# A change to a kernel

A Trainium2 kernel in raw Bass. Each change is traced through the code before it is run; then its result is given, and at the end why.

## The inputs

From the reference program:

~~~python
D_MODEL = 1024
BATCH = 1
SEQ = 512
DEPTH = 1
DEC_BATCH = 1
DEC_SEQ = 1024
PAST_LEN = 128
GRID_W = 64
HEAD_DIM = 64
N_Q_HEADS = 8
N_KV_HEADS = 2
Q_PER_KV = N_Q_HEADS // N_KV_HEADS
ATTN_WIDTH = N_Q_HEADS * HEAD_DIM
KV_WIDTH = N_KV_HEADS * HEAD_DIM
POOL_WINDOWS = (2, 4, 8, 16)
N_POOL_GROUPS = len(POOL_WINDOWS)
POOL_WIDTH = D_MODEL - ATTN_WIDTH
POOL_GROUP_DIM = POOL_WIDTH // N_POOL_GROUPS
MIX_WIDTH = ATTN_WIDTH + POOL_WIDTH
IN_WIDTH = ATTN_WIDTH + 2 * KV_WIDTH + POOL_WIDTH
D_FF = 4 * D_MODEL
Q_BLOCK = 128
ROPE_THETA = 10000.0
EPS = 1e-6
kernel_name = "hymba_attn_pool_encoder"
_drawn_inputs = setup_inputs
def setup_inputs(seed: int = 0) -> dict:
    key = jax.random.key(seed)
    ks = jax.random.split(key, 13)
    f32 = jnp.float32
    def nrm(k, shape, scale):
        return jax.random.normal(k, shape, f32) * scale
    return {
        "x_prompt": nrm(ks[0], (BATCH, SEQ, D_MODEL), 1.0),
        "x_sample": nrm(ks[1], (DEC_BATCH, DEC_SEQ, D_MODEL), 1.0),
        "norm1_g": 1.0 + nrm(ks[2], (DEPTH, D_MODEL), 0.05),
        "w_in": nrm(ks[3], (DEPTH, D_MODEL, IN_WIDTH), D_MODEL ** -0.5),
        "q_norm_g": 1.0 + nrm(ks[4], (DEPTH, HEAD_DIM), 0.05),
        "k_norm_g": 1.0 + nrm(ks[5], (DEPTH, HEAD_DIM), 0.05),
        "w_pool": nrm(ks[6], (DEPTH, N_POOL_GROUPS, POOL_GROUP_DIM, POOL_GROUP_DIM), POOL_GROUP_DIM ** -0.5),
        "pool_scale": 1.0 + nrm(ks[7], (DEPTH, POOL_WIDTH), 0.1),
        "w_out": nrm(ks[8], (DEPTH, MIX_WIDTH, D_MODEL), MIX_WIDTH ** -0.5),
        "norm2_g": 1.0 + nrm(ks[9], (DEPTH, D_MODEL), 0.05),
        "w_up": nrm(ks[10], (DEPTH, D_MODEL, D_FF), D_MODEL ** -0.5),
        "w_down": nrm(ks[11], (DEPTH, D_FF, D_MODEL), D_FF ** -0.5),
    }
def setup_inputs(seed=0):
    import zlib
    import numpy as np
    out = dict(_drawn_inputs(seed))
    spreads = {}
    factors = {'q_norm_g': 8.0, 'k_norm_g': 8.0}
    for name, (base, spread) in spreads.items():
        noise = np.random.default_rng([zlib.crc32(name.encode()), seed]).standard_normal(out[name].shape)
        drawn = base * np.exp(spread * noise) if base else spread * noise
        out[name] = __import__('jax').numpy.asarray(drawn.astype(out[name].dtype))
    for name, factor in factors.items():
        out[name] = (out[name] * factor).astype(out[name].dtype)
    return out
~~~

## The kernel

This version passes the check below. Parts that the changes do not touch are left out, as marked.

~~~python
from contextlib import ExitStack
import numpy as np
import concourse.bass as bass
from concourse import mybir
ALU = mybir.AluOpType
ACT = mybir.ActivationFunctionType
AX = mybir.AxisListType
F32 = mybir.dt.float32
F32R = mybir.dt.float32r
P = 128
D = 1024
KT = D // P
HEAD = 64
NQ, NKV = 8, 2
NQK = NQ + NKV
ATT = NQ * HEAD
QKW = NQK * HEAD
QKVW = ATT + 2 * NKV * HEAD
# ... lines 19 to 22 left out
T = SEQ_P + SEQ_S
TT = T // P
NB = T // 512
FF = 4 * D
FC = 256
FT = FC // P
# ... lines 29 to 35 left out
SEQS = ((0, SEQ_P), (SEQ_P, SEQ_S))
UP0 = (0, SEQ_P + 2 * PAD)
UPW = T + 4 * PAD
def hybrid_layer(nc, x, g1, w_in, gqk, w_pool, pool_scale, w_out, g2, w_up, w_down,
                 ident_d, rope_d, edge_d, y):
    with ExitStack() as ctx:
# ... lines 42 to 51 left out
        ssqk = at("ssqk", 864, [NQK])
        rsqk = at("rsqk", 928, [NQK])
# ... lines 54 to 58 left out
        msqk = at("msqk", 1184, [NQK])
        epsx = at("epsx", 1248, [1])
        epsqk = at("epsqk", 1280, [NQK])
# ... lines 62 to 73 left out
        R = X + 24576 + 4 * GROUPS * UPW
# ... lines 75 to 77 left out
        S = R + 43008
# ... lines 79 to 115 left out
        wdhi = at("wdhi", R2 + 49152, [FT, D], F32R)
        wdlo = at("wdlo", R2 + 57344, [FT, D], F32R)
        hid_hi = at("hid_hi", C, [3, FT, 512], F32R)
        hid_lo = at("hid_lo", C + 12288, [3, FT, 512], F32R)
# ... lines 120 to 122 left out
        wdraw = at("wdraw", C + 49152, [FT, D])
# ... lines 124 to 150 left out
        u_done = sem("u_done")
        u_saved = sem("u_saved")
        qk_copied = sem("qk_copied")
        qk_squared = sem("qk_squared")
        v_hi = sem("v_hi")
        v_lo = sem("v_lo")
        qk_summed = sem("qk_summed")
        msqk_done = sem("msqk_done")
        rsqk_done = sem("rsqk_done")
        qn_done = sem("qn_done")
        qg_done = sem("qg_done")
        cos_done = sem("cos_done")
        sin_done = sem("sin_done")
        rope_done = sem("rope_done")
        qkT_done = sem("qkT_done")
        qkT_saved = sem("qkT_saved")
# ... lines 167 to 203 left out
        x2_done = sem("x2_done")
# ... lines 205 to 208 left out
        xs2_done = sem("xs2_done")
        xT2_done = sem("xT2_done")
        h2_hi = sem("h2_hi")
        h2_lo = sem("h2_lo")
        y_in = [sem(f"y_in{b}") for b in range(NB)]
        wu_in = sem("wu_in")
        wd_in = sem("wd_in")
        wu_hi = sem("wu_hi")
        wu_lo = sem("wu_lo")
        wd_hi = sem("wd_hi")
        wd_lo = sem("wd_lo")
        up_done = sem("up_done")
        relu_done = sem("relu_done")
        sq_done = sem("sq_done")
        hid_hi_done = sem("hid_hi_done")
        hid_lo_done = sem("hid_lo_done")
# ... lines 225 to 230 stand in the diff
            def __init__(self, n):
                self.n = n
                self.start, self.len = SEQS[n]
                self.per = 1 if n == 0 else 4
                self.tiles = 1024 // self.len
                self.halves = 2 if n == 0 else 1
                self.kts = self.len // P
            def job(self, pair, idx):
                return NQ // 2 * self.n + pair * self.per + idx
            def turn(self, pair, idx, k):
# ... lines 241 to 292 left out
        def unit_columns(m):
            g, b = m // NB, m % NB
# ... lines 295 to 299 left out
        def _(sp):
# ... lines 301 to 310 left out
                if k == 4:
                    load_x(2, 0)
            for k in (0, KT // 2):
                sp.dma_start(wraw[:, k:k + KT // 2, QKVW:],
                             w_in[k * P:(k + KT // 2) * P, QKVW:].rearrange("(k p) n -> p k n", p=P)
                             ).then_inc(w_u_in[k // (KT // 2)], 16)
            load_x(3, 1)
            sp.dma_start(gqkb[:], gqk.partition_broadcast(P)).then_inc(gqk_in, 16)
            sp.dma_start(rope[:, 0], rope_d[0]).then_inc(rope_in[0], 16)
            sp.dma_start(rope[:, 1], rope_d[1]).then_inc(rope_in[1], 16)
            sp.dma_start(edge[:], edge_d).then_inc(pool_in, 16)
# ... lines 322 to 328 stand in the diff
                for i in range(2):
                    load_x(h * 2 + i, i)
                    load_rope(h * 2 + i - 2, i)
            load_rope(TT - 2, 0)
            load_rope(TT - 1, 1)
            def double_k(seg, kv):
                a, b = kv * 64, (1 - kv) * 64
                for ready, kx in ((k_hi, KA[seg]), (k_lo, KB[seg])):
                    sp.wait_ge(ready, seg * NKV + kv + 1)
                    sp.dma_start(kx[b:b + 64, kv].bitcast(F32), kx[a:a + 64, kv].bitcast(F32)
# ... lines 339 to 346 stand in the diff
            def move_out(s, pair, idx, half):
                n = s.out(pair, idx, half)
                a, b = half * 64, (1 - half) * 64
                sp.wait_ge(o_copied, n + 1)
                sp.dma_start(o_part[a:a + 64], o_full[b:b + 64, half]).then_inc(o_moved[half], 16)
            for pair in range(NQ // 2):
                if pair < NKV:
                    double_k(1, pair)
                for half in range(2):
                    move_out(seqs[0], pair, 0, half)
# ... lines 357 to 360 left out
                if idx == 2:
                    sp.wait_ge(s_done, seqs[1].group(NQ // 2, 0, 0))
                    sp.dma_start(woraw[:, 4:], wo[:, 4:]).then_inc(wo_in[1], 16)
                move_out(seqs[1], NQ // 2 - 1, idx, idx % 2)
            sp.dma_start(g2b[:], g2.partition_broadcast(P)).then_inc(g2_in, 16)
            sp.wait_ge(wo_hi, KT)
            sp.wait_ge(wo_lo, KT)
            for i in range(2):
                sp.dma_start(x2in[:, i], x[i * P:(i + 1) * P]).then_inc(x2_in[i], 16)
            sp.dma_start(wuraw[:], w_up[0]).then_inc(wu_in, 16)
# ... lines 371 to 391 stand in the diff
            reload(1)
            reload(2)
            with sp.Fori(1, NCH) as c:
                sp.wait_ge(wu_hi, c)
                sp.wait_ge(wu_lo, c)
                sp.dma_start(wuraw[:], w_up[bass.ds(c, 1)].rearrange("a p k f -> (a p) k f")).then_inc(wu_in, 16)
                sp.wait_ge(wd_hi, c)
                sp.wait_ge(wd_lo, c)
                sp.dma_start(wdraw[:], w_down[bass.ds(c * FC, FC)].rearrange("(f p) n -> p f n", p=P)
                             ).then_inc(wd_in, 16)
            for b in range(NB - 1):
                sp.wait_ge(acc_done, (NCH - 1) * TT + 4 * (b + 1))
                sp.dma_start(y[b * 512:(b + 1) * 512].rearrange("(t p) n -> p t n", p=P),
                             yacc[:, 4 * b:4 * b + 4]).then_inc(y_out, 16)
            for t in range(TT - 4, TT):
                sp.wait_ge(acc_done, (NCH - 1) * TT + t + 1)
                sp.dma_start(y[t * P:(t + 1) * P], yacc[:, t]).then_inc(y_out, 16)
# ... lines 409 to 414 stand in the diff
                return pe.matmul(out, w_lo, m_hi, start=False, stop=stop)
            def transpose_x(t):
                pe.wait_ge(xs_done, t + 1)
                pe.wait_ge(hT_lo, t)
                for k in range(KT):
                    mm = pe.transpose(psw[:, k * P:(k + 1) * P], xs[:, k * P:(k + 1) * P], ident[:])
                mm.then_inc(xT_done, 1)
# ... lines 422 to 431 stand in the diff
                        mm = three(out, hThi[buf][:, k, tok:tok + P], hTlo[buf][:, k, tok:tok + P],
# ... lines 433 to 439 stand in the diff
                    c0 = QKVW + g * P
                    for k in range(KT):
                        mm = three(ps[:, 4 + g // 2, (g % 2) * 256:(g % 2) * 256 + 256],
                                   wihi[:, k, c0:c0 + P], wilo[:, k, c0:c0 + P],
# ... lines 444 to 451 stand in the diff
                mm.then_inc(qkT_done, 1)
            def project_block(n, last):
                for i in range(4):
                    t = n * 4 + i
                    project_qkv(t, i)
                    if not (last and i >= 2):
                        transpose_x(t + 2)
                    if i % 2:
                        def between(g):
                            if g == 2:
# ... lines 462 to 485 left out
            def transpose_p(s, pair, idx, k):
# ... lines 487 to 491 left out
                for qt in range(4):
                    u, c0 = (qt, 0) if s.n else (2 * half + qt // 2, (qt % 2) * 512)
                    c0 += (k % s.kts) * P
                    mm = pe.transpose(ps[:, 4 + k % 3, qt * P:(qt + 1) * P],
                                      prob[s.parity(pair, idx)][:, u, c0:c0 + P], ident[:])
# ... lines 497 to 525 left out
                        parts = [scores, values] if (k + 1) % s.kts else [values, scores]
                        for part in parts:
                            if part is values:
                                values(s, pair, idx, k)
                            elif scored_in(s, pair, idx, k):
                                scores(*scored_in(s, pair, idx, k))
                        if last and idx == 3:
                            if k == 0:
                                map_pool(0)
                            map_pool(k + 1)
            def first_scores(u):
# ... lines 537 to 544 stand in the diff
            transpose_x(1)
            with pe.Fori(0, NB - 1) as n:
# ... lines 547 to 554 stand in the diff
            scores(seqs[0], 1, 0, 2)
            for pair in range(NQ // 2):
                attend(seqs[0], pair)
            with pe.Fori(0, NQ // 2 - 1) as pair:
                attend(seqs[1], pair)
            attend(seqs[1], NQ // 2 - 1, True)
            for m in range(9, GROUPS * NB):
                map_pool(m)
# ... lines 563 to 569 stand in the diff
                    for c in (chi, clo):
                        for h in range(2):
                            pe.matmul(ps[:, 2 * i + h], c[:, i, k], wohi[:, k, h * 512:(h + 1) * 512],
                                      start=(k == 0 and c is chi), stop=False)
                for k in range(KT):
                    if isinstance(t, int) and t == 0:
                        pe.wait_ge(wo_lo, k + 1)
                    for h in range(2):
                        mm = pe.matmul(ps[:, 2 * i + h], chi[:, i, k], wolo[:, k, h * 512:(h + 1) * 512],
# ... lines 579 to 586 stand in the diff
            project_out(0, 0)
            with pe.Fori(0, TT // 2 - 1) as h2:
                t = h2 * 2 + 1
                for i in range(2):
                    project_out(t + i, (1 + i) % 2)
                    transpose_x2(t + i - 1)
# ... lines 593 to 599 stand in the diff
                    n = (c * NB + b) * FT + f
                    if not isinstance(n, int) or n >= 2:
                        pe.wait_ge(relu_done, n - 1)
                    for k in range(KT):
                        mm = three(ps[:, 6 + f], wuhi[:, k, f * P:(f + 1) * P], wulo[:, k, f * P:(f + 1) * P],
                                   h2hi[:, k, b * 512:(b + 1) * 512], h2lo[:, k, b * 512:(b + 1) * 512],
                                   k == 0, k == KT - 1)
                    mm.then_inc(up_done, 1)
# ... lines 608 to 614 stand in the diff
                    n = c * TT + t
                    if not isinstance(n, int) or n >= 3:
                        pe.wait_ge(acc_done, n - 2)
                    tok = (t % 4) * P
                    for h in range(2):
                        for f in range(FT):
                            mm = three(ps[:, 2 * (t % 3) + h],
                                       hid_hi[:, b, f, tok:tok + P], hid_lo[:, b, f, tok:tok + P],
                                       wdhi[:, f, h * 512:(h + 1) * 512], wdlo[:, f, h * 512:(h + 1) * 512],
                                       f == 0, f == FT - 1)
                    mm.then_inc(down_done, 1)
            def mlp_chunk(c, between=None):
                up_block(c, 0, between)
                up_block(c, 1)
                down_block(c, 0)
                up_block(c, 2)
                down_block(c, 1)
                down_block(c, 2)
            mlp_chunk(0, lambda: transpose_x2(TT - 1))
            with pe.Fori(1, NCH) as c:
# ... lines 635 to 640 stand in the diff
                act.wait_ge(x_in[i], 16 * (t // 2) + 16)
                act.wait_ge(msx_done, t)
                act.wait_ge(ssx_done, t)
                act.activation(junk[:], xin[:, i], ACT.Square, scale=D ** -0.5, accum_out=ssx[:]).then_inc(ssx_done, 1)
            def split_hT(t, i):
                act.wait_ge(xT_done, t + 1)
                copy(hThi[i // 2][:, :, (i % 2) * P:(i % 2) * P + P],
                     psw[:, 0:D].rearrange("p (k c) -> p k c", k=KT)).then_inc(hT_hi, 1)
            def split_wi(k):
                act.wait_ge(w_in_in[k], 16)
                copy(wihi[:, k, 0:QKVW], wraw[:, k, 0:QKVW]).then_inc(wi_hi, 1)
            def split_wi_u(k):
# ... lines 653 to 659 stand in the diff
            split_wi(0)
            square_x(1, 1)
            split_hT(0, 0)
            for k in range(1, 3):
                split_wi(k)
            split_hT(1, 1)
            for k in range(3, 6):
                split_wi(k)
            square_x(2, 0)
            for k in range(6, KT):
                split_wi(k)
            for k in range(KT):
# ... lines 672 to 678 stand in the diff
            def split_q(s, pair, idx, unit):
                j = s.job(pair, idx)
                half = s.half_of(idx, unit * s.kts)
                a, c0 = half * 64, s.start + idx // 2 * 512
                if not isinstance(j, int) or j >= 2:
                    act.wait_ge(s_done, GRP * (j - 1))
                if isinstance(j, int) and j == 0 and unit == 0:
                    act.wait_ge(xT_done, TT)
                copy(Qs[a:a + 64, 2 * s.parity(pair, idx) + unit], QT[a:a + 64, bass.ds(pair, 1), c0:c0 + 512]
                     .rearrange("p a c -> p (a c)")).then_inc(q_hi, 1)
            def exps(s, pair, idx, u):
                act.wait_ge(max_done, s.group(pair, idx, u) + 1)
                b = s.parity(pair, idx)
                for h in range(s.tiles):
                    c0, q = h * s.len, u * s.tiles + h
                    ins = act.activation(prob[b][:, u, c0:c0 + s.len],
                                         psw[:, (u % 2) * 1024 + c0:(u % 2) * 1024 + c0 + s.len],
                                         ACT.Exp, bias=nmax[:, b, q:q + 1], accum_out=rsum[:, b, q:q + 1])
                ins.then_inc(exp_done, 1)
            def project_block(n, last):
# ... lines 699 to 713 stand in the diff
                    if last and i == 1:
                        split_k(0, 0)
                        split_k(0, 1)
                        for unit in range(2):
                            split_q(seqs[0], 0, 0, unit)
# ... lines 719 to 725 stand in the diff
                        split_q(seqs[0], 1, 0, 1)
# ... lines 727 to 733 stand in the diff
            with act.Fori(0, NB - 1) as n:
                project_block(n, False)
            project_block(NB - 1, True)
            def split_p(s, pair, idx, k):
                act.wait_ge(pT_done, s.turn(pair, idx, k) + 1)
                copy(pThi[:, k % 4], ps[:, 4 + k % 3]).then_inc(pT_hi, 1)
            def copy_out(s, pair, idx, half):
                n = s.out(pair, idx, half * (s.n == 0))
                last = s.kts * (half + 1) if s.n == 0 else STEPS
                act.wait_ge(pv_done, s.turn(pair, idx, last))
# ... lines 744 to 750 left out
            def split_d(m):
                g, b, c0 = unit_columns(m)
# ... lines 753 to 756 left out
                copy(dhi[:, m % 4], up[:, g, c0:c0 + 512]).then_inc(d_hi, 1)
# ... lines 758 to 765 left out
            def attend(s, pair, last=False):
                for idx in range(s.per):
                    for k in range(STEPS):
# ... lines 769 to 778 left out
                            split_p(*transposed_in(s, pair, idx, k))
                        if k % s.kts == s.kts - 1:
                            copy_out(s, pair, idx, s.half_of(idx, k))
                        if exped_in(s, pair, idx, k):
                            exps(*exped_in(s, pair, idx, k))
                        if q_split_in(s, pair, idx, k):
                            split_q(*q_split_in(s, pair, idx, k))
                        if last and idx == 2 and k % 2 == 0:
                            split_d(k // 2)
                        if last and idx == 1 and k == 6:
# ... lines 789 to 795 stand in the diff
            split_p(seqs[0], 0, 0, 1)
            exps(seqs[0], 1, 0, 1)
            for pair in range(NQ // 2):
                attend(seqs[0], pair)
            with act.Fori(0, NQ // 2 - 1) as pair:
                attend(seqs[1], pair)
            attend(seqs[1], NQ // 2 - 1, True)
            split_d(11)
            save_z(9)
            def split_c(t, i):
                if not isinstance(t, int) or t >= 2:
# ... lines 807 to 813 stand in the diff
            def split_h2(t):
                act.wait_ge(xT2_done, t + 1)
                copy(h2hi[:, :, bass.ds(t * P, P)], psw[:, 2048:3072].rearrange("p (k c) -> p k c", k=KT)
                     ).then_inc(h2_hi, 1)
            def split_wu(c):
                act.wait_ge(wu_in, 16 * c + 16)
                act.wait_ge(up_done, FT * NB * c)
                copy(wuhi[:], wuraw[:]).then_inc(wu_hi, 1)
            act.wait_ge(z_act, GROUPS)
            split_c(0, 0)
# ... lines 824 to 826 left out
            act.wait_ge(z_dve, GROUPS * NB - GROUPS)
# ... lines 828 to 830 left out
            with act.Fori(0, TT // 2 - 1) as h2:
                t = h2 * 2 + 1
                for i in range(2):
                    split_c(t + i + 1, i % 2)
                    square_x2(t + i, (1 + i) % 2)
                    split_h2(t + i - 1)
            square_x2(TT - 1, 1)
            split_h2(TT - 2)
            split_h2(TT - 1)
            def hidden(c, b):
# ... lines 841 to 855 stand in the diff
                if not last:
                    split_wu(c + 1)
            act.wait_ge(ss2_done, TT)
            with act.Fori(0, NCH - 1) as c:
                mlp_chunk(c, False)
# ... lines 861 to 866 stand in the diff
                dve.wait_ge(rsx_done, t + 1)
                dve.wait_ge(xT_done, t)
                dve.scalar_tensor_tensor(xs[:], xin[:, i], rsx[:, 0:1], g1b[:], ALU.mult, ALU.mult
                                         ).then_inc(xs_done, 1)
            def split_hT(t, i):
                dve.wait_ge(hT_hi, t + 1)
                c0 = (i % 2) * P
                minus(hTlo[i // 2][:, :, c0:c0 + P], psw[:, 0:D].rearrange("p (k c) -> p k c", k=KT),
                      hThi[i // 2][:, :, c0:c0 + P]).then_inc(hT_lo, 1)
            def split_wi(k):
# ... lines 877 to 895 left out
            def split_k(seg, kv):
                c0, n = SEQS[seg]
                a = kv * 64
                dve.wait_ge(k_hi, seg * NKV + kv + 1)
                minus(KB[seg][a:a + 64, kv], QT[a:a + 64, 4, c0:c0 + n], KA[seg][a:a + 64, kv]
# ... lines 901 to 910 left out
                                  AX.X, ALU.max, negate=True).then_inc(max_done, 1)
            def inverses(s, pair, idx, u):
                b, q0, q1 = s.parity(pair, idx), u * s.tiles, (u + 1) * s.tiles
                dve.wait_ge(exp_done, s.group(pair, idx, u) + 1)
                dve.reciprocal(rinv[:, b, q0:q1], rsum[:, b, q0:q1]).then_inc(inv_done, 1)
            def project_block(n, last):
                for i in range(4):
                    t = n * 4 + i
                    dve.wait_ge(v_hi, t + 1)
                    minus(V[:, bass.ds(t, 1), :, HEAD:].rearrange("p a v d -> p (a v) d"),
# ... lines 921 to 927 stand in the diff
                    if not (last and i >= 1):
                        scale_x(t + 3, (i + 3) % 2)
                    if last and i == 1:
                        split_k(0, 0)
                        split_k(0, 1)
                        split_q(0, 0)
                        split_q(0, 1)
# ... lines 935 to 955 stand in the diff
            project_block(NB - 1, True)
            def group_values(pair, part):
                k0, k1 = part * 4, part * 4 + 4
                t0 = SEQS[1][0] // P
                dve.tensor_copy(Vg[:, k0:k1], V[:, t0 + k0:t0 + k1, bass.ds(pair_kv(pair), 1), :]
                                .rearrange("p t a d -> p t (a d)").bitcast(F32)).then_inc(vg_done, 1)
            def split_p(s, pair, idx, k):
                dve.wait_ge(pT_hi, s.turn(pair, idx, k) + 1)
                minus(pTlo[:, k % 4], ps[:, 4 + k % 3], pThi[:, k % 4]).then_inc(pT_lo, 1)
            def save_z(m):
# ... lines 966 to 1027 left out
            def residual(t, i):
                dve.wait_ge(out_done, t + 1)
                dve.wait_ge(x2_in[i], 16 * (t // 2) + 16)
                dve.tensor_tensor(x2in[:, i], x2in[:, i], psw[:, i * 1024:(i + 1) * 1024], ALU.add
                                  ).then_inc(x2_done, 1)
            def scale_x2(t, i):
                dve.wait_ge(rs2_done, t + 1)
                dve.wait_ge(xT2_done, t)
                dve.scalar_tensor_tensor(xs2[:], x2in[:, i], rsx[:, 0:1], g2b[:], ALU.mult, ALU.mult
                                         ).then_inc(xs2_done, 1)
            def split_h2(t):
                dve.wait_ge(h2_hi, t + 1)
                minus(h2lo[:, :, bass.ds(t * P, P)], psw[:, 2048:3072].rearrange("p (k c) -> p k c", k=KT),
                      h2hi[:, :, bass.ds(t * P, P)]).then_inc(h2_lo, 1)
# ... lines 1042 to 1061 left out
                for i in range(2):
                    split_c(t + i + 1, i % 2)
                    residual(t + i, (1 + i) % 2)
                    split_h2(t + i - 1)
                    scale_x2(t + i, (1 + i) % 2)
            residual(TT - 1, 1)
            split_h2(TT - 2)
            scale_x2(TT - 1, 1)
            split_h2(TT - 1)
            def hidden(c, b):
# ... lines 1072 to 1086 stand in the diff
                hidden(c, 0)
                dve.wait_ge(wd_hi, c + 1)
                minus(wdlo[:], wdraw[:], wdhi[:]).then_inc(wd_lo, 1)
                hidden(c, 1)
                accumulate(c, 0)
                hidden(c, 2)
                accumulate(c, 1)
                if not last:
                    split_wu(c + 1)
                accumulate(c, 2)
            with dve.Fori(0, NCH - 1) as c:
                mlp_chunk(c, False)
# ... lines 1099 to 1104 stand in the diff
            pool.wait_ge(mexp_set, 1)
            def rsqrt_mean(out, tmp, total, eps, started, done, n):
                pool.tensor_tensor(tmp, total, eps, ALU.add).then_inc(started, 1)
                pool.wait_ge(started, n + 1)
                pool.tensor_tensor(out, tmp, mexp[:, 0:tmp.shape[1]], ALU.pow).then_inc(done, 1)
            def norm_x(t):
                pool.wait_ge(ssx_done, t + 1)
                pool.wait_ge(xs_done, t)
                rsqrt_mean(rsx[:], msx[:], ssx[:], epsx[:], msx_done, rsx_done, t)
            norm_x(0)
            norm_x(1)
            norm_x(2)
            pool.wait_ge(gqk_in, 16)
            pool.tensor_scalar(gqkb[:, 0:NQ], gqkb[:, 0:NQ], SCALE, 1.0, ALU.mult, ALU.mult
                               ).then_inc(gq_scaled, 1)
            pool.memset(up[:], 0.0).then_inc(pads, 1)
            def project_block(n, last):
                for i in range(4):
# ... lines 1123 to 1134 stand in the diff
                    for to in range(2):
                        ins = pool.tensor_tensor(o4[:, :, :, to], q4[:, :, :, 1 - to],
                                                 sn[:, :, to].unsqueeze(1).to_broadcast([P, NQK, 2, HEAD // 4]),
                                                 ALU.mult)
                    ins.then_inc(sin_done, 1)
            with pool.Fori(0, NB - 1) as n:
                project_block(n, False)
            project_block(NB - 1, True)
            steps = [(s, g, m) for s in range(2) for g in range(GROUPS) for m in range(g + 2)]
            def window_step(k):
# ... lines 1145 to 1162 left out
                c0 = pool_pos(s)
                pool.tensor_tensor(up[:, g, c0:c0 + n], sums, up[:, g, c0:c0 + n], ALU.subtract
# ... lines 1165 to 1182 left out
            def split_q(s, pair, idx, normalized):
                a, b = idx % 2 * 64, (1 - idx % 2) * 64
                c0, m = s.start + idx // 2 * 512, s.out(pair, idx, 0) - NQ + 1
# ... lines 1186 to 1189 left out
                pool.tensor_tensor(Qs[b:b + 64, 2 * (idx % 2)], QT[a:a + 64, pair, c0:c0 + 512],
                                   Qs[a:a + 64, 2 * (idx % 2)].bitcast(F32), ALU.subtract).then_inc(q_lo[1], 1)
                pool.wait_ge(q_lo[1], m)
            def add_out(n, normalized):
                half = n % 2
                pair, c0 = (n // 2, 0) if n < NQ else ((n - NQ) // 4, SEQS[1][0] + (n - NQ) % 4 // 2 * 512)
# ... lines 1196 to 1199 left out
                if n >= OUTS - 2:
                    pool.wait_ge(d_lo, GROUPS * NB)
                pool.wait_ge(o_copied, n + 1)
                pool.wait_ge(o_moved[half], 16 * (n // 2 + 1))
                pool.tensor_tensor(concat[a:a + 64, pair, c0:c0 + 512], o_full[a:a + 64, half],
                                   o_part[a:a + 64], ALU.add).then_inc(o_saved, 1)
                pool.wait_ge(o_saved, n + 1)
            def split_d(m):
                _, _, c0 = unit_columns(m)
                g = m // NB
                pool.wait_ge(d_hi, m + 1)
                pool.tensor_tensor(dlo[:, m % 4], up[:, g, c0:c0 + 512], dhi[:, m % 4].bitcast(F32),
                                   ALU.subtract).then_inc(d_lo, 1)
            for u in range(GRP):
# ... lines 1214 to 1221 stand in the diff
                        nxt, nxt2, nxt3 = (later_job(s, pair, idx, a) for a in (1, 2, 3))
                        n, g = s.out(pair, idx, 0), s.group(pair, idx, 0)
                        if nxt:
                            normalize(*nxt, 1)
                            normalize(*nxt, 2)
                        if n and n < OUTS - 1:
                            add_out(n - 1, min(g + GRP + 3, GROUPS_ALL))
                        if nxt:
                            normalize(*nxt, 3)
                        if nxt3 and nxt3[0].n:
# ... lines 1232 to 1235 left out
                        if nxt2:
                            normalize(*nxt2, 0)
                        elif nxt:
                            for m in range(4):
                                split_d(m)
                        if s.n == 0:
                            add_out(n, g + 2 * GRP + 1)
            for m in range(4, GROUPS * NB):
                split_d(m)
            add_out(OUTS - 2, GROUPS_ALL)
# ... lines 1246 to 1252 stand in the diff
def rope_tables():
    f32 = np.float32
    n_freq = HEAD // 4
    inv = (f32(THETA) ** (-np.arange(n_freq, dtype=f32) / f32(n_freq))).astype(f32)
    out = []
    for _, n in SEQS:
        pos = np.arange(n)
        ids = np.stack([pos // GRID_W, pos % GRID_W], 1).astype(f32)
        ang = (ids[:, :, None] * inv).astype(f32)
        c, s = np.cos(ang), np.sin(ang)
# ... lines 1263 to 1303 left out
~~~

## The check

Each version is built for the chip and then run in the instruction-level simulator with its race detector on. The run must end, and the outputs must be finite and agree with the reference within bounds. A version can fail by a data race, a semaphore race, a deadlock, NaN or inf, wrong values, a read of memory that it has not written, or a refusal by the build. The simulator fills memory that was never written with NaN and refuses most reads of bytes that still belong to an earlier tile. The race detector takes semaphore waits and drains, with what follows from them, as order. Queue order serves between TensorE's matmuls and transposes, except in the row-tile case below; on another engine it does not order a compute instruction's write after an earlier compute instruction's read, whatever the distance. It also counts as data races, when nothing orders them, two engines on one PSUM bank and 32-partition quadrant, reads included; two matmuls from different row tiles of one tiling mode into one bank and quadrant; and two Pool instructions in which different Q7 cores both read or both write the same 16 partitions, the cores being counted from each operand's start partition. A wait on an engine's compute instruction covers its earlier compute instructions. Most reads of SBUF or PSUM bytes last written under another tensor's name are refused, padding included.

## Change 1, to the kernel above

~~~diff
--- before.py
+++ after.py
@@ -225,6 +225,7 @@
         down_done = sem("down_done")
         acc_done = sem("acc_done")
         y_out = sem("y_out")
+        FIRST = 1
         block = ctx.enter_context(nc.Block())
         STEPS, GRP = 8, 4
         class Seq:
@@ -322,7 +323,7 @@
             sp.dma_start(pscale[:], pool_scale).then_inc(pool_in, 16)
             def load_rope(t, i):
                 sp.wait_ge(cos_done, t - 1)
-                sp.wait_ge(sin_done, t - 1)
+                sp.wait_ge(sin_done, FIRST + t - 1)
                 sp.dma_start(rope[:, i], rope_d[bass.ds(t, 1)].rearrange("a p c h -> (a p) c h")
                              ).then_inc(rope_in[i], 16)
             with sp.Fori(2, TT // 2) as h:
@@ -339,8 +340,8 @@
                                  ).then_inc(k_dup[seg], 16)
             double_k(0, 0)
             double_k(0, 1)
-            sp.wait_ge(u_done, TT // 2)
-            sp.wait_ge(qkT_saved, TT)
+            sp.wait_ge(u_done, FIRST + TT // 2)
+            sp.wait_ge(qkT_saved, FIRST + TT)
             wo = w_out.rearrange("(k p) n -> p k n", p=P)
             sp.dma_start(wp_raw[:], w_pool.rearrange("g c e -> c g e")).then_inc(wp_in, 16)
             sp.dma_start(woraw[:, 0:4], wo[:, 0:4]).then_inc(wo_in[0], 16)
@@ -371,21 +372,21 @@
             with sp.Fori(0, TT // 2 - 1) as h:
                 t = h * 2
                 for i in range(2):
-                    sp.wait_ge(x2_done, t + i + 1)
+                    sp.wait_ge(x2_done, FIRST + t + i + 1)
                     sp.dma_start(y[bass.ds((t + i) * P, P)], x2in[:, i]).then_inc(x2_stored[i], 16)
                 for i in range(2):
                     sp.wait_ge(x2_stored[i], t * 8 + 16)
-                    sp.wait_ge(xs2_done, t + i + 1)
+                    sp.wait_ge(xs2_done, FIRST + t + i + 1)
                     sp.dma_start(x2in[:, i], x[bass.ds((t + i + 2) * P, P)]).then_inc(x2_in[i], 16)
             for i in range(2):
-                sp.wait_ge(x2_done, TT - 1 + i)
+                sp.wait_ge(x2_done, FIRST + TT - 1 + i)
                 sp.dma_start(y[(TT - 2 + i) * P:(TT - 1 + i) * P], x2in[:, i]).then_inc(x2_stored[i], 16)
             def reload(b):
                 sp.dma_start(yacc[:, 4 * b:4 * b + 4],
                              y[b * 512:(b + 1) * 512].rearrange("(t p) n -> p t n", p=P)).then_inc(y_in[b], 16)
             sp.wait_ge(out_done, TT)
             reload(0)
-            sp.wait_ge(xs2_done, TT)
+            sp.wait_ge(xs2_done, FIRST + TT)
             sp.wait_ge(x2_stored[0], 8 * TT)
             sp.wait_ge(x2_stored[1], 8 * TT)
             sp.dma_start(wdraw[:], w_down[0:FC].rearrange("(f p) n -> p f n", p=P)).then_inc(wd_in, 16)
@@ -409,6 +410,8 @@
             sp.wait_ge(y_out, 16 * (NB - 1 + 4))
         @block.tensor
         def _(pe):
+            for count in (u_done, down_done, qkT_done):
+                pe.sem_inc(count, FIRST)
             def three(out, w_hi, w_lo, m_hi, m_lo, start, stop):
                 pe.matmul(out, w_hi, m_hi, start=start, stop=False)
                 pe.matmul(out, w_hi, m_lo, start=False, stop=False)
@@ -422,10 +425,10 @@
             def project_qkv(t, i):
                 buf, tok = i // 2, (i % 2) * P
                 pe.wait_ge(hT_lo, t + 1)
-                pe.wait_ge(qk_copied, t)
+                pe.wait_ge(qk_copied, FIRST + t)
                 for out, c0, c1 in ((ps[:, 2, :], 0, 512), (ps[:, 3, 0:QKVW - 512], 512, QKVW)):
                     if c0:
-                        pe.wait_ge(v_lo, t)
+                        pe.wait_ge(v_lo, FIRST + t)
                     for k in range(KT):
                         if i == 0 and c0 == 0:
                             pe.wait_ge(wi_lo, k + 1)
@@ -433,7 +436,7 @@
                                    wihi[:, k, c0:c1], wilo[:, k, c0:c1], k == 0, k == KT - 1)
                 mm.then_inc(qkv_done, 1)
             def project_u(p, buf, between):
-                pe.wait_ge(u_saved, p)
+                pe.wait_ge(u_saved, FIRST + p)
                 pe.wait_ge(wi_u_lo, KT)
                 for g in range(GROUPS):
                     between(g)
@@ -444,8 +447,8 @@
                                    hThi[buf][:, k, :], hTlo[buf][:, k, :], k == 0, k == KT - 1)
                 mm.then_inc(u_done, 1)
             def transpose_qk(t, i):
-                pe.wait_ge(rope_done, t + 1)
-                pe.wait_ge(qkT_saved, t)
+                pe.wait_ge(rope_done, FIRST + t + 1)
+                pe.wait_ge(qkT_saved, FIRST + t)
                 for j in range(5):
                     mm = pe.transpose(psw[:, 3072 + j * P:3072 + (j + 1) * P],
                                       roped[:, i % 2, 2 * j:2 * j + 2].rearrange("p h d -> p (h d)"), ident[:])
@@ -537,8 +540,8 @@
                 if u == 0:
                     pe.wait_ge(hT_lo, TT)
                 if u == 1:
-                    pe.wait_ge(qk_copied, TT)
-                    pe.wait_ge(v_lo, TT)
+                    pe.wait_ge(qk_copied, FIRST + TT)
+                    pe.wait_ge(v_lo, FIRST + TT)
                 scores(seqs[0], 0, 0, u)
             pe.wait_ge(ident_in, 16)
             transpose_x(0)
@@ -547,8 +550,8 @@
                 project_block(n, False)
             project_block(NB - 1, True)
             scores(seqs[0], 1, 0, 0)
-            pe.wait_ge(u_saved, TT // 2)
-            pe.wait_ge(qkT_saved, TT)
+            pe.wait_ge(u_saved, FIRST + TT // 2)
+            pe.wait_ge(qkT_saved, FIRST + TT)
             transpose_p(seqs[0], 0, 0, 0)
             scores(seqs[0], 1, 0, 1)
             transpose_p(seqs[0], 0, 0, 1)
@@ -563,7 +566,7 @@
             def project_out(t, i):
                 pe.wait_ge(c_lo, t + 1)
                 if not isinstance(t, int) or t >= 2:
-                    pe.wait_ge(x2_done, t - 1)
+                    pe.wait_ge(x2_done, FIRST + t - 1)
                 for k in range(KT):
                     if isinstance(t, int) and t == 0:
                         pe.wait_ge(wo_hi, k + 1)
@@ -579,8 +582,8 @@
                                        start=False, stop=(k == KT - 1))
                 mm.then_inc(out_done, 1)
             def transpose_x2(t):
-                pe.wait_ge(xs2_done, t + 1)
-                pe.wait_ge(h2_lo, t)
+                pe.wait_ge(xs2_done, FIRST + t + 1)
+                pe.wait_ge(h2_lo, FIRST + t)
                 for k in range(KT):
                     mm = pe.transpose(psw[:, 2048 + k * P:2048 + (k + 1) * P], xs2[:, k * P:(k + 1) * P], ident[:])
                 mm.then_inc(xT2_done, 1)
@@ -593,7 +596,7 @@
             project_out(TT - 1, 1)
             transpose_x2(TT - 2)
             def up_block(c, b, between=None):
-                pe.wait_ge(h2_lo, 4 * (b + 1))
+                pe.wait_ge(h2_lo, FIRST + 4 * (b + 1))
                 if b == 0:
                     pe.wait_ge(wu_lo, c + 1)
                 for f in range(FT):
@@ -608,7 +611,7 @@
                     if between and f == 0:
                         between()
             def down_block(c, b):
-                pe.wait_ge(hid_lo_done, (c * NB + b + 1) * FT)
+                pe.wait_ge(hid_lo_done, FIRST + (c * NB + b + 1) * FT)
                 if b == 0:
                     pe.wait_ge(wd_lo, c + 1)
                 for t in range(4 * b, 4 * b + 4):
@@ -635,6 +638,8 @@
                 mlp_chunk(c)
         @block.scalar
         def _(act):
+            for count in (qk_copied, u_saved, qkT_saved, hid_hi_done):
+                act.sem_inc(count, FIRST)
             def copy(out, in_, **kw):
                 return act.activation(out, in_, ACT.Copy, **kw)
             def square_x(t, i):
@@ -653,7 +658,7 @@
                 act.wait_ge(w_u_in[k // (KT // 2)], 16)
                 copy(wihi[:, k, QKVW:], wraw[:, k, QKVW:]).then_inc(wi_u_hi, 1)
             def save_qkT(t):
-                act.wait_ge(qkT_done, t + 1)
+                act.wait_ge(qkT_done, FIRST + t + 1)
                 copy(QT[:, :, bass.ds(t * P, P)], psw[:, 3072:3072 + 5 * P].rearrange("p (j c) -> p j c", j=5)
                      ).then_inc(qkT_saved, 1)
             square_x(0, 0)
@@ -672,7 +677,7 @@
                 split_wi_u(k)
             def split_k(seg, kv):
                 c0, n = SEQS[seg]
-                act.wait_ge(qkT_saved, (c0 + n) // P)
+                act.wait_ge(qkT_saved, FIRST + (c0 + n) // P)
                 act.wait_ge(ssx_done, TT)
                 a = kv * 64
                 copy(KA[seg][a:a + 64, kv], QT[a:a + 64, 4, c0:c0 + n]).then_inc(k_hi, 1)
@@ -699,15 +704,15 @@
                 for i in range(4):
                     t = n * 4 + i
                     act.wait_ge(qkv_done, t + 1)
-                    act.wait_ge(qn_done, t)
+                    act.wait_ge(qn_done, FIRST + t)
                     copy(qk[:].rearrange("p h d -> p (h d)"), psw[:, 1024:1024 + QKW]).then_inc(qk_copied, 1)
                     copy(V[:, bass.ds(t, 1), :, 0:HEAD].rearrange("p a v d -> p (a v) d"),
                          ps[:, 3, P:2 * P].rearrange("p (v d) -> p v d", v=NKV)).then_inc(v_hi, 1)
-                    act.wait_ge(qk_copied, t + 1)
-                    act.wait_ge(qk_summed, t)
+                    act.wait_ge(qk_copied, FIRST + t + 1)
+                    act.wait_ge(qk_summed, FIRST + t)
                     act.activation(qksq[:], qk[:], ACT.Square, scale=HEAD ** -0.5).then_inc(qk_squared, 1)
                     if not (last and i >= 2):
-                        act.wait_ge(u_done, n * 2 + i // 2)
+                        act.wait_ge(u_done, FIRST + n * 2 + i // 2)
                         split_hT(t + 2, (i + 2) % 4)
                     if not (last and i >= 1):
                         square_x(t + 3, (i + 3) % 2)
@@ -719,7 +724,7 @@
                     if i % 2:
                         save_qkT(t - 1)
                     if last and i == 3:
-                        act.wait_ge(u_done, TT // 2 - 1)
+                        act.wait_ge(u_done, FIRST + TT // 2 - 1)
                         exps(seqs[0], 0, 0, 0)
                         split_q(seqs[0], 1, 0, 0)
                         exps(seqs[0], 0, 0, 1)
@@ -727,7 +732,7 @@
                         exps(seqs[0], 0, 0, 2)
                     if i % 2:
                         p = n * 2 + i // 2
-                        act.wait_ge(u_done, p + 1)
+                        act.wait_ge(u_done, FIRST + p + 1)
                         copy(up[:, :, bass.ds(p * 256 + PAD + 2 * PAD * ((n + 1) // 2), 256)],
                              psw[:, 2048:3072].rearrange("p (g c) -> p g c", g=GROUPS)).then_inc(u_saved, 1)
                         save_qkT(t)
@@ -789,7 +794,7 @@
                             split_wp()
             exps(seqs[0], 0, 0, 3)
             split_q(seqs[0], 2, 0, 0)
-            act.wait_ge(u_done, TT // 2)
+            act.wait_ge(u_done, FIRST + TT // 2)
             exps(seqs[0], 1, 0, 0)
             split_p(seqs[0], 0, 0, 0)
             split_q(seqs[0], 2, 0, 1)
@@ -807,7 +812,7 @@
                     act.wait_ge(out_done, t - 1)
                 copy(chi[:, i], concat[:, :, bass.ds(t * P, P)]).then_inc(c_hi, 1)
             def square_x2(t, i):
-                act.wait_ge(x2_done, t + 1)
+                act.wait_ge(x2_done, FIRST + t + 1)
                 act.wait_ge(ms2_done, t)
                 act.wait_ge(ss2_done, t)
                 act.activation(junk2[:], x2in[:, i], ACT.Square, scale=D ** -0.5, accum_out=ssx[:]).then_inc(ss2_done, 1)
@@ -841,15 +846,15 @@
                 for f in range(FT):
                     n = (c * NB + b) * FT + f
                     act.wait_ge(up_done, n + 1)
-                    act.wait_ge(sq_done, n)
-                    act.wait_ge(hid_hi_done, n)
+                    act.wait_ge(sq_done, FIRST + n)
+                    act.wait_ge(hid_hi_done, FIRST + n)
                     act.activation(relu[:], ps[:, 6 + f], ACT.Relu).then_inc(relu_done, 1)
                     act.wait_ge(relu_done, n + 1)
                     act.activation(hid_hi[:, b, f], relu[:], ACT.Square).then_inc(hid_hi_done, 1)
             def mlp_chunk(c, last):
                 hidden(c, 0)
                 act.wait_ge(wd_in, 16 * c + 16)
-                act.wait_ge(down_done, TT * c)
+                act.wait_ge(down_done, FIRST + TT * c)
                 copy(wdhi[:], wdraw[:]).then_inc(wd_hi, 1)
                 hidden(c, 1)
                 hidden(c, 2)
@@ -861,6 +866,8 @@
             mlp_chunk(NCH - 1, True)
         @block.vector
         def _(dve):
+            for count in (qk_summed, qn_done, sq_done, v_lo, h2_lo, x2_done, xs2_done, rope_done, hid_lo_done):
+                dve.sem_inc(count, FIRST)
             def minus(out, a, b):
                 return dve.tensor_tensor(out, a, b.bitcast(F32), ALU.subtract)
             def scale_x(t, i):
@@ -921,7 +928,7 @@
                           ps[:, 3, P:2 * P].rearrange("p (v d) -> p v d", v=NKV),
                           V[:, bass.ds(t, 1), :, 0:HEAD].rearrange("p a v d -> p (a v) d")).then_inc(v_lo, 1)
                     dve.wait_ge(qk_squared, t + 1)
-                    dve.wait_ge(msqk_done, t)
+                    dve.wait_ge(msqk_done, FIRST + t)
                     dve.tensor_reduce(ssqk[:], qksq[:], AX.X, ALU.add).then_inc(qk_summed, 1)
                     if not (last and i >= 2):
                         split_hT(t + 2, (i + 2) % 4)
@@ -935,21 +942,21 @@
                     if last and i == 3:
                         maxes(seqs[0], 0, 0, 0)
                     dve.wait_ge(rsqk_done, t + 1)
-                    dve.wait_ge(sin_done, t)
+                    dve.wait_ge(sin_done, FIRST + t)
                     dve.tensor_tensor(qn[:], qk[:], rsqk[:].unsqueeze(2).to_broadcast([P, NQK, HEAD]), ALU.mult
                                       ).then_inc(qn_done, 1)
-                    dve.wait_ge(qn_done, t + 1)
+                    dve.wait_ge(qn_done, FIRST + t + 1)
                     dve.tensor_tensor(qn[:], qn[:], gqkb[:], ALU.mult).then_inc(qg_done, 1)
                     if last and i == 3:
                         maxes(seqs[0], 0, 0, 1)
                     dve.wait_ge(qg_done, t + 1)
                     dve.wait_ge(rope_in[i % 2], 16 * (t // 2) + 16)
-                    dve.wait_ge(qkT_done, t - i % 2)
+                    dve.wait_ge(qkT_done, FIRST + t - i % 2)
                     r = roped[:, i % 2]
                     dve.tensor_tensor(r, qn[:], rope[:, i % 2, 0].unsqueeze(1).to_broadcast([P, NQK, HEAD]),
                                       ALU.mult).then_inc(cos_done, 1)
                     dve.wait_ge(cos_done, t + 1)
-                    dve.wait_ge(sin_done, t + 1)
+                    dve.wait_ge(sin_done, FIRST + t + 1)
                     dve.tensor_tensor(r, r, qsin[:], ALU.add).then_inc(rope_done, 1)
             with dve.Fori(0, NB - 1) as n:
                 project_block(n, False)
@@ -1072,15 +1079,15 @@
                 for f in range(FT):
                     n = (c * NB + b) * FT + f
                     dve.wait_ge(relu_done, n + 1)
-                    dve.wait_ge(hid_lo_done, n)
+                    dve.wait_ge(hid_lo_done, FIRST + n)
                     dve.tensor_tensor(hsq[:], relu[:], relu[:], ALU.mult).then_inc(sq_done, 1)
-                    dve.wait_ge(sq_done, n + 1)
-                    dve.wait_ge(hid_hi_done, n + 1)
+                    dve.wait_ge(sq_done, FIRST + n + 1)
+                    dve.wait_ge(hid_hi_done, FIRST + n + 1)
                     minus(hid_lo[:, b, f], hsq[:], hid_hi[:, b, f]).then_inc(hid_lo_done, 1)
             def accumulate(c, b):
                 dve.wait_ge(y_in[b], 16)
                 for t in range(4 * b, 4 * b + 4):
-                    dve.wait_ge(down_done, c * TT + t + 1)
+                    dve.wait_ge(down_done, FIRST + c * TT + t + 1)
                     r = (t % 3) * 1024
                     dve.tensor_tensor(yacc[:, t], yacc[:, t], psw[:, r:r + 1024], ALU.add).then_inc(acc_done, 1)
             def mlp_chunk(c, last):
@@ -1099,6 +1106,8 @@
             mlp_chunk(NCH - 1, True)
         @block.gpsimd
         def _(pool):
+            for count in (msqk_done, sin_done):
+                pool.sem_inc(count, FIRST)
             pool.memset(mexp[:], -0.5)
             pool.memset(epsx[:], EPS)
             pool.memset(epsqk[:], EPS).then_inc(mexp_set, 1)
@@ -1123,12 +1132,12 @@
                     t = n * 4 + i
                     if not (last and i >= 1):
                         norm_x(t + 3)
-                    pool.wait_ge(qk_summed, t + 1)
-                    pool.wait_ge(qn_done, t)
+                    pool.wait_ge(qk_summed, FIRST + t + 1)
+                    pool.wait_ge(qn_done, FIRST + t)
                     rsqrt_mean(rsqk[:], msqk[:], ssqk[:], epsqk[:], msqk_done, rsqk_done, t)
                     pool.wait_ge(qg_done, t + 1)
                     pool.wait_ge(rope_in[i % 2], 16 * (t // 2) + 16)
-                    pool.wait_ge(rope_done, t)
+                    pool.wait_ge(rope_done, FIRST + t)
                     q4 = qn[:].rearrange("p h (a s f) -> p h a s f", a=2, s=2)
                     o4 = qsin[:].rearrange("p h (a s f) -> p h a s f", a=2, s=2)
                     sn = rope[:, i % 2, 1].rearrange("p (a s f) -> p a s f", a=2, s=2)
@@ -1214,8 +1223,8 @@
                 normalize(seqs[0], 0, 0, u)
             normalize(seqs[0], 1, 0, 0)
             pool.wait_ge(pool_in, 2 * 16)
-            pool.wait_ge(u_saved, TT // 2)
-            pool.wait_ge(u_done, TT // 2)
+            pool.wait_ge(u_saved, FIRST + TT // 2)
+            pool.wait_ge(u_done, FIRST + TT // 2)
             for s in seqs:
                 for pair in range(NQ // 2):
                     for idx in range(s.per):
@@ -1246,7 +1255,7 @@
             add_out(OUTS - 1, GROUPS_ALL)
             def norm_x2(t):
                 pool.wait_ge(ss2_done, t + 1)
-                pool.wait_ge(xs2_done, t)
+                pool.wait_ge(xs2_done, FIRST + t)
                 rsqrt_mean(rsx[:], msx[:], ssx[:], epsx[:], ms2_done, rs2_done, t)
             with pool.Fori(0, TT) as t:
                 norm_x2(t)
~~~

### Trace

1. Hunks in order.
- Names: `FIRST = 1`, a Python constant before the block.
- sp: `sin_done` in `load_rope`; `u_done` and `qkT_saved` before the `wp_raw` load; `x2_done` and `xs2_done` in the x2 loop, its tail and before the `wdraw` load.
- pe: adds `pe.sem_inc` on `u_done`, `down_done`, `qkT_done`; shifts waits on `qk_copied`, `v_lo`, `u_saved`, `rope_done`, `qkT_saved`, `x2_done`, `xs2_done`, `h2_lo`, `hid_lo_done`.
- act: adds `act.sem_inc` on `qk_copied`, `u_saved`, `qkT_saved`, `hid_hi_done`; shifts waits on `qkT_done`, `qkT_saved`, `qn_done`, `qk_copied`, `qk_summed`, `u_done`, `x2_done`, `sq_done`, `hid_hi_done`, `down_done`.
- dve: adds nine `dve.sem_inc`; shifts waits on `msqk_done`, `sin_done`, `qn_done`, `qkT_done`, `hid_lo_done`, `sq_done`, `hid_hi_done`, `down_done`.
- pool: adds `pool.sem_inc` on `msqk_done` and `sin_done`; shifts waits on `qk_summed`, `qn_done`, `rope_done`, `u_saved`, `u_done`, `xs2_done`.
No buffer, bank, shape or address changes.

2. Does the added increment come from the engine that already increments each semaphore? `mm.then_inc(u_done, 1)`, `mm.then_inc(down_done, 1)` and `mm.then_inc(qkT_done, 1)` are pe's. The copies with `qk_copied`, `u_saved`, `qkT_saved` and the Square with `hid_hi_done` are act's. `qk_summed`, `qn_done`, `sq_done`, `v_lo`, `h2_lo`, `x2_done`, `xs2_done`, `rope_done` and `hid_lo_done` are all attached to dve instructions. `msqk_done` and `sin_done` are pool's. The increment stands first in each engine's stream, so the added count precedes that engine's own. No two engines increment one of these semaphores in the printed lines.

3. Could start-up block? At t = 0, `pe.wait_ge(qk_copied, FIRST + t)` asks for 1, and act's first lines give 1 unconditionally. The same goes for `act.wait_ge(qn_done, FIRST + t)`, `dve.wait_ge(msqk_done, FIRST + t)` and `pool.wait_ge(rope_done, FIRST + t)`. No added instruction waits on anything, so no new cycle arises.

4. Rope chain. `load_rope(2, 0)` waits `cos_done` >= 1 (not pre-incremented, not shifted) and `sin_done` >= 2, which is FIRST plus sin of t = 0. Before the change this was 1 completion, and it still is. The last call, `load_rope(TT - 1, 1)`, has `cos_done` >= TT - 2 and `sin_done` >= TT - 1, again TT - 2 completions. Balanced.

5. Projection chain on act and pe, middle trip t = 5. `act.wait_ge(qk_copied, FIRST + t + 1)` asks for 7, that is 6 copies, t = 0 to 5. `act.wait_ge(qk_summed, FIRST + t)` asks for 6, five reductions. `pe.wait_ge(v_lo, FIRST + t)` asks for five v splits. `act.wait_ge(u_done, FIRST + n * 2 + i // 2)` with n = 1, i = 1 gives 3, two projections as before. These agree.

6. MLP. `dve.wait_ge(hid_hi_done, FIRST + n + 1)` at n = 0 asks for 2, so one Square. `act.wait_ge(down_done, FIRST + TT * c)` at c = 0 asks for 1 and passes at once, as 0 did. `dve.wait_ge(down_done, FIRST + c * TT + t + 1)` at c = 0, t = 0 asks for 2. `pe.wait_ge(h2_lo, FIRST + 4 * (b + 1))` at b = 0 asks for 5, four splits. All keep their meaning.

7. Is some wait on a pre-incremented semaphore reached under another name? Semaphores are passed as arguments in one printed place:
`rsqrt_mean(rsqk[:], msqk[:], ssqk[:], epsqk[:], msqk_done, rsqk_done, t)`.
Inside, `pool.tensor_tensor(tmp, total, eps, ALU.add).then_inc(started, 1)`, then `pool.wait_ge(started, n + 1)`, then `pool.tensor_tensor(out, tmp, mexp[:, 0:tmp.shape[1]], ALU.pow).then_inc(done, 1)`. Here `started` is `msqk_done` and n is t. This body is unshifted, while `for count in (msqk_done, sin_done): pool.sem_inc(count, FIRST)` raises the semaphore.

8. First trip by hand, t = 0. After `pool.sem_inc`, `msqk_done` = 1. The add writing `msqk` is issued and will raise it to 2 on completion. The wait asks for 0 + 1 = 1, already true. The pow reading `msqk` therefore issues without the add's completion. At t = 1 the semaphore is 2 after the first add, the wait asks for 2, and again the second add need not have finished. On the last trip, t = TT - 1, TT is met by FIRST plus TT - 1 adds. Every trip lacks one completion.

9. Does anything else order that write and read? Between add and pow there stands only this wait. The waits before the add, `pool.wait_ge(qk_summed, FIRST + t + 1)` and `pool.wait_ge(qn_done, FIRST + t)`, concern earlier work. The two instructions cover the same partitions, so each Q7 core reads its own share; but the check takes semaphore waits and drains as order, and exempts only TensorE instructions for queue order. The Trainium skill's GPSIMD page says that completion does not hold back the next Pool instruction and only gates waiters on the semaphore. The pair on `msqk` is a write followed by an unordered read.

10. The helper's other uses: `norm_x` passes `msx_done` and `norm_x2` passes `ms2_done`; neither is pre-incremented, so `n + 1` remains exact there. The second side of `msqk`, the rewrite at t + 1, stays ordered: pool waits `qn_done` at FIRST + t + 1, whose dve multiply follows `rsqk_done` >= t + 1, and that follows the pow. `ssqk` rewriting waits `msqk_done` at FIRST + t, t adds, which is correct.

11. Is it instead a semaphore race? The wait for 1 is met by the early `sem_inc` from the same stream, placed before it, and every increment of `msqk_done` is pool's and in sequence. The fault is that the wait covers too little, which surfaces in the memory accesses. Left-out lines may hold further waits on the raised semaphores; they cannot restore this order, since step 9's two instructions stand next to each other in print.

12. Weighing: the shifted waits balance, and the one in `rsqrt_mean` reached through `started` does not. It is met on the first tile of the projection, on every schedule, long before any output exists. Wrong or unfinished values in `rsqk` would follow only after the detector has a pair to report. The forecast is a data race on `msqk` between Pool's add and pow.

Verdict before the run: it fails with a data race (chance of passing: 4 in 100).

### Result

The version failed with a data race.

~~~text
RaceCondition: Single-core race (core 0)
READ(msqk_61) without proper synchronization with prior op WRITE(msqk_61) which is Pool instruction #19, but this READ is only synchronized with Pool instructions through #17.
Prior Instruction I-6024 :  PL TensorTensor wait:S[qn_done]>=R[Pool_tmp_6021] out=[dt.float32@msqk_61_set:[[10, 128], [1, 10]]] in=[dt.float32@ssqk_54_set:[[10, 128], [1, 10]], dt.float32@epsqk_63_set:[[10, 128], [1, 10]]] op=AluOpType.add  update:S[msqk_done]++1
Current Instruction I-6026 :  PL TensorTensor wait:S[msqk_done]>=R[Pool_tmp_6021] out=[dt.float32@rsqk_55_set:[[10, 128], [1, 10]]] in=[dt.float32@msqk_61_set:[[10, 128], [1, 10]], dt.float32@mexp_56_set:[[10, 128], [1, 10]]] op=AluOpType.pow  update:S[rsqk_done]++1
~~~

## Trying a fix

Steps 7 to 9 found it: the WRITE(msqk_61) is the add I-6024, Pool #19; the READ is the pow I-6026, synchronized only through #17. The helper must ask for FIRST more here; raising the argument alone leaves norm_x and norm_x2 exact.

~~~diff
--- before.py
+++ after.py
@@ -1135,5 +1135,5 @@
                     pool.wait_ge(qk_summed, FIRST + t + 1)
                     pool.wait_ge(qn_done, FIRST + t)
-                    rsqrt_mean(rsqk[:], msqk[:], ssqk[:], epsqk[:], msqk_done, rsqk_done, t)
+                    rsqrt_mean(rsqk[:], msqk[:], ssqk[:], epsqk[:], msqk_done, rsqk_done, FIRST + t)
                     pool.wait_ge(qg_done, t + 1)
                     pool.wait_ge(rope_in[i % 2], 16 * (t // 2) + 16)
~~~

In the helper, n serves only the wait on started, which now asks for FIRST + t + 1: the early increment and all t + 1 adds. The add itself needs no later event, so no deadlock arises. The other printed waits on raised semaphores are already shifted. The remaining risk is an unshifted wait in a left-out line, which this first race would have hidden; since the diff shows every changed line, that risk is likely small. Chance of passing: 92 in 100.

The patched version passed the check.

The pass confirms that `FIRST + t` cures the fault: the pow again waits for its own tile's add, as before the change. It was not run on a chip. No overlap and no part of the change is given up, and the two other printed calls, with `msx_done` and `ms2_done`, need no mending. The forecast's "likely small" was a guess about left-out lines, and its reason does not support it: that the diff shows every changed line means only that any wait in a left-out line is unshifted. The run found no second fault.

## Why change 1 failed

The rule is the stated check: it takes semaphore waits and drains as order, and on Pool queue order alone does not put a read after the write just before it. Before the change the count started at 0, so `pool.wait_ge(started, n + 1)` demanded t + 1 completed adds, the current one included.

Chip: not run, unclear. `msqk` covers all partitions, so each Q7 core reads its own share; the Trainium skill's GPSIMD page makes stale reads explicit across cores.

The trace in hindsight. The forecast was right, by the true cause. Steps 7 and 8 decided it, following `msqk_done` into `rsqrt_mean` as `started`.

Step 7 is false in "Semaphores are passed as arguments in one printed place": three calls of `rsqrt_mean` are printed, in `project_block`, `norm_x` and `norm_x2`. Only the first passes a raised semaphore, as step 10 goes on to show.

The message reports a race in memory accesses, as step 11 has it.

To carry over. When a semaphore is given a head start and its waits are shifted, follow it through every helper that receives it under a parameter name, and recompute the wait threshold there for the first trip.
